# A change to a kernel

A Trainium2 kernel in Tile for eight cores. Each change is traced through the code before it is run; then its result is given, and at the end why.

## The inputs

From the reference program:

~~~python
D_MODEL = 1024
BATCH = 1
SEQ = 512
DEPTH = 1
ROPE_THETA = 10000.0
NORM_EPS = 1e-6
GN_EPS = 1e-5
RET_HEADS = 4
RET_DK = 64
RET_DV = 128
RET_CHUNK = 128
NSA_HEADS = 8
NSA_KV_HEADS = 2
NSA_DK = 64
NSA_GROUP = NSA_HEADS // NSA_KV_HEADS
CMP_BLOCK = 32
CMP_STRIDE = 16
CMP_HID = 256
SLC_BLOCK = 64
SLC_TOPK = 16
SLC_LOCAL = 2
WINDOW = 512
NSA_QBLOCK = 128
SEL_BIG = 1e9
NEG = -1e30
D_RET = RET_HEADS * RET_DV
D_NSA = NSA_HEADS * NSA_DK
D_MIX = D_RET + D_NSA
RET_QK = RET_HEADS * RET_DK
NSA_KV = NSA_KV_HEADS * NSA_DK
NSA_GATES = 3 * NSA_HEADS
SPLITS = [RET_QK, RET_QK, D_RET, D_RET, D_NSA] + [NSA_KV] * 6 + [NSA_GATES]
IN_COLS = sum(SPLITS)
D_FF = 2816
CONV_WIDTH = 3
kernel_name = 'hybrid_retention_nsa_convffn_sandwich'
_drawn_inputs = setup_float32
def setup_float32(seed: int = 0) -> dict:
    key = jax.random.key(0)
    ks = jax.random.split(key, 20)
    L = DEPTH
    def nrm(k, shape, scale):
        return jax.random.normal(k, shape, jnp.float32) * scale
    def gain(k, shape):
        return 1.0 + 0.02 * jax.random.normal(k, shape, jnp.float32)
    return {
        'x': nrm(ks[0], (BATCH, SEQ, D_MODEL), 1.0),
        'norm_mix_pre': gain(ks[1], (L, D_MODEL)),
        'w_in': nrm(ks[2], (L, D_MODEL, IN_COLS), D_MODEL ** -0.5),
        'ret_gn_w': gain(ks[3], (L, D_RET)),
        'cmp_k_pos': nrm(ks[4], (L, CMP_BLOCK, NSA_DK), 0.02),
        'cmp_k_w1': nrm(ks[5], (L, CMP_BLOCK * NSA_DK, CMP_HID), (CMP_BLOCK * NSA_DK) ** -0.5),
        'cmp_k_w2': nrm(ks[6], (L, CMP_HID, NSA_DK), CMP_HID ** -0.5),
        'cmp_v_pos': nrm(ks[7], (L, CMP_BLOCK, NSA_DK), 0.02),
        'cmp_v_w1': nrm(ks[8], (L, CMP_BLOCK * NSA_DK, CMP_HID), (CMP_BLOCK * NSA_DK) ** -0.5),
        'cmp_v_w2': nrm(ks[9], (L, CMP_HID, NSA_DK), CMP_HID ** -0.5),
        'w_out': nrm(ks[10], (L, D_MIX, D_MODEL), D_MIX ** -0.5),
        'norm_mix_post': gain(ks[11], (L, D_MODEL)),
        'norm_ffn_pre': gain(ks[12], (L, D_MODEL)),
        'ffn_w_up': nrm(ks[13], (L, D_MODEL, 2 * D_FF), D_MODEL ** -0.5),
        'ffn_conv': nrm(ks[14], (L, CONV_WIDTH, 2 * D_FF), CONV_WIDTH ** -0.5),
        'ffn_w_down': nrm(ks[15], (L, D_FF, D_MODEL), D_FF ** -0.5),
        'norm_ffn_post': gain(ks[16], (L, D_MODEL)),
    }
def setup_float32(seed=0):
    import zlib
    import numpy as np
    out = dict(_drawn_inputs(seed))
    spreads = {}
    factors = {'ret_gn_w': 3.929,
     'cmp_k_pos': 64.0,
     'cmp_v_pos': 6.579,
     'norm_mix_post': 3.439,
     'norm_ffn_pre': 3.483,
     'norm_ffn_post': 17.482}
    for name, (base, spread) in spreads.items():
        noise = np.random.default_rng([zlib.crc32(name.encode()), seed]).standard_normal(out[name].shape)
        drawn = base * np.exp(spread * noise) if base else spread * noise
        out[name] = __import__('jax').numpy.asarray(drawn.astype(out[name].dtype))
    for name, factor in factors.items():
        out[name] = (out[name] * factor).astype(out[name].dtype)
    return out
def setup_inputs():
    return {k: jnp.asarray(v).astype(jnp.bfloat16) for k, v in setup_float32(0).items()}
~~~

## The kernel

This version passes the check below. Parts that the changes do not touch are left out, as marked.

~~~python
# ... lines 1 to 3 stand in the diff
from concourse import mybir
BF = mybir.dt.bfloat16
F32 = mybir.dt.float32
AF = mybir.ActivationFunctionType
ALU = mybir.AluOpType
AX = mybir.AxisListType
ET = mybir.EngineType
GROUPS = [list(range(8))]
EPS = 1e-6
GN_EPS = 1e-5
NEG = -1e30
def input_shard_spec():
    r4 = ("core_b", "hbm")
    r8 = ("core_a", "core_b", "hbm")
    return {
        "cmp_k_w1": (None, r4, None),
        "cmp_v_w1": (None, r4, None),
# ... lines 21 to 26 left out
def _tables():
# ... lines 28 to 70 left out
    names = list(c)
# ... lines 72 to 76 left out
def kernel(tc, ins, outs):
    from concourse.masks import make_identity
    nc = tc.nc
    V, S, T, G = nc.vector, nc.scalar, nc.tensor, nc.gpsimd
    const_np, offs, cs_np, ret_np = _tables()
    const_d = nc.inline_tensor(const_np, name="tconst")
    cs_d = nc.inline_tensor(cs_np, name="tcs")
    ret_d = nc.inline_tensor(ret_np, name="tret")
    x = ins["x"][0]
    w_in = ins["w_in"][0].rearrange("(k p) c -> p k c", p=128)
    w_out = ins["w_out"][0]
    w_up = ins["ffn_w_up"][0].rearrange("(k p) c -> p k c", p=128)
    w_dn = ins["ffn_w_down"][0]
    out = outs[0][0]
    with (
# ... lines 92 to 98 stand in the diff
        def tpb(shape=(128, 1024)):
# ... lines 100 to 105 stand in the diff
        nw = sb.tile([8, 128], BF, name="nw")
        S.dma_start(out=nw[:], in_=ins["norm_mix_pre"][0].rearrange("(k p) -> k p", p=128))
        posw = sb.tile([8, 128], BF, name="posw")
        dmy = sb.tile([128, 2], F32, name="dmy")
        epst = sb.tile([128, 1], F32, name="epst")
        V.memset(epst[:], EPS)
        S.activation(dmy[:, 0:1], epst[:], AF.Sqrt)
        pv = V.partition_id()
        zt = sb.tile([128, 512], BF, name="zt")
        V.memset(zt[:], 0.0)
        ident = sb.tile([128, 128], BF, name="ident")
        make_identity(nc, ident[:])
        mhalf = sb.tile([128, 4], F32, name="mhalf")
        V.memset(mhalf[:], -0.5)
        one = sb.tile([128, 128], BF, name="one")
        V.memset(one[:], 1.0)
        cst = sb.tile([128, const_np.shape[1]], BF, name="cst")
        def C(nm, rows=128):
            o, n = offs[nm]
            return cst[0:rows, o:o + n]
        pid = nc.sync.partition_id()
        g = pid // 4
        b = (pid // 2) % 2
        p = pid % 2
        rh = pid // 2
        h0 = g * 4 + p * 2 + b
        h1 = g * 4 + p * 2 + 1 - b
        wq = sb.tile([128, 8, 128], BF, name="wq")
        wkk = sb.tile([128, 8, 64], BF, name="wkk")
        wr = sb.tile([128, 8, 128], BF, name="wr")
        wc = sb.tile([128, 8, 128], BF, name="wc")
        wt = sb.tile([128, 8, 195], BF, name="wt")
        wg = sb.tile([128, 8, 24], BF, name="wg")
        def wload(dst, off, n=64):
            nc.sync.dma_start(out=dst, in_=w_in[:, :, bass.ds(off, n)])
        wload(wc[:, :, 0:64], g * 64 + 2048)
# ... lines 142 to 155 stand in the diff
        rcs = sb.tile([128, 2, 512], BF, name="rcs")
        nc.sync.dma_start(
            out=rcs[:], in_=ret_d[bass.ds(rh, 1), :, :].rearrange("o p (a t) -> p (o a) t", a=2)
        )
        wload(wg[:], 2816, 24)
        wload(wt[:, :, 0:64], b * 256 + g * 64 + 2432)
        wload(wt[:, :, 64:128], pid * 64 + 512)
        wload(wt[:, :, 131:195], pid * 64 + 1024)
        w2 = sb.tile([128, 2, 2, 64], BF, name="w2")
        nc.sync.dma_start(out=w2[:, 0], in_=ins["cmp_k_w2"][0].rearrange("(m p) c -> p m c", p=128))
        nc.sync.dma_start(out=w2[:, 1], in_=ins["cmp_v_w2"][0].rearrange("(m p) c -> p m c", p=128))
        gn = sb.tile([128, 1], BF, name="gn")
# ... lines 168 to 174 stand in the diff
            nc.sync.dma_start(out=cw[:, 0, 0:352], in_=ins["ffn_conv"][0][:, bass.ds(pid * 352, 352)])
            nc.sync.dma_start(out=cw[:, 1, 0:352], in_=ins["ffn_conv"][0][:, bass.ds(pid * 352 + 2816, 352)])
            for hf in range(2):
                nc.sync.dma_start(out=xo[64 * hf:64 * hf + 64], in_=x[bass.ds(pid * 64, 64), 512 * hf:512 * hf + 512])
                wbv = wb[64 * hf:64 * hf + 64]
                for j, nm in enumerate(("norm_mix_post", "norm_ffn_pre", "norm_ffn_post")):
# ... lines 181 to 192 stand in the diff
                T.matmul(wm[:], zt[:, 0:128], zt[:], start=True, stop=True)
        warm(5)
        nwp = tpb((128, 16))
        T.transpose(nwp[:, 0:8], nw[:], ident[0:8, 0:8])
        nwT = sb.tile([128, 8], F32, name="nwT")
        V.tensor_copy(nwT[:], nwp[:, 0:8])
        ss = sb.tile([128, 4], F32, name="ss")
        hT = sb.tile([128, 8, 512], BF, name="hT", tag="h8")
        def sumsq(i, e):
            junk = wk.tile([128, 1024], BF, name="junk", tag="cv0")
            if e is S:
                S.activation(junk[:], x_sb[:, i], AF.Square, accum_out=ss[:, i:i + 1])
            else:
                e.scalar_tensor_tensor(
# ... lines 207 to 214 stand in the diff
                tv = tp[:].rearrange("p (k t) -> p k t", k=4)
                for i in (2 * h, 2 * h + 1):
                    for k in range(4):
                        T.transpose(tv[:, k, 128 * (i - 2 * h):128 * (i - 2 * h + 1)],
                                    x_sb[:, i, 128 * (4 * kb + k):128 * (4 * kb + k + 1)], ident[:])
# ... lines 220 to 231 stand in the diff
                T.matmul(pt[0:n, :], w[:, k, :], hT[:, k, :], start=(k == 0), stop=(k == 7))
            return pt
        def xcopy(pt, n):
            xb = wk.tile([128, 512], BF, name="xb", tag="xb")
            S.copy(xb[0:n], pt[0:n, :])
            return xb
        def ropeab(xb, n, tab):
            ab = wk.tile([128, 2, 512], BF, name="ab", tag="cv1")
# ... lines 240 to 246 stand in the diff
        V.reciprocal(rs[:], rs[:])
        rsb = sb.tile([128, 4], BF, name="rsb")
        V.tensor_copy(rsb[:], rs[:])
        dg = sb.tile([128, 4, 128], BF, name="dg")
        V.tensor_tensor(out=dg[:], in0=ident[:].unsqueeze(1).to_broadcast([128, 4, 128]),
                        in1=rsb[:].unsqueeze(2).to_broadcast([128, 4, 128]), op=ALU.mult)
# ... lines 253 to 258 stand in the diff
        V.tensor_copy(posT[:], ppos[:])
        V.tensor_copy(rbc[:], rp[:])
        pk_ = proj(wkk, 64)
        kvc = sb.tile([128, 512], BF, name="kvc")
        V.tensor_mul(kvc[:], pc_[:], rbc[:])
        blk = sb.tile([128, 8, 31], BF, name="blk")
        kv16 = kvc[:].rearrange("p (n l) -> p n l", l=16)
        n0 = V.snap((pv // 2) % 2)
        l0 = V.snap((pv % 2) * 8)
        V.tensor_tensor(
            out=blk[:].rearrange("p l n -> p n l"),
            in0=kv16[:, bass.ds(n0, 31), bass.ds(l0, 8)],
            in1=posT[:].unsqueeze(1).to_broadcast([128, 31, 8]), op=ALU.add,
        )
        csr = sb.tile([128, 2, 512], BF, name="csr")
        V.tensor_mul(csr[:], cs[:], rbc[:].unsqueeze(1).to_broadcast([128, 2, 512]))
        rcr = sb.tile([128, 2, 512], BF, name="rcr")
# ... lines 276 to 282 stand in the diff
            for l in range(8):
                T.matmul(hk[:, 31 * m:31 * m + 31], w1[0:64, l, 128 * m:128 * m + 128], blk[0:64, l, :],
# ... lines 285 to 300 stand in the diff
            nc.sync.dma_start(out=wo[:, 4 * q:4 * q + 4], in_=w_out[512 * q:512 * q + 512, :].rearrange("(k p) c -> p k c", p=128))
        wu = sb.tile([128, 8, 2, 352], BF, name="wu")
        G.tensor_copy(wu[0:1, 0:8:4, :, 0:1], hpart[0:1, 0:1].unsqueeze(1).unsqueeze(1).to_broadcast([1, 2, 2, 1]))
        for hf in range(2):
            for s in range(2):
                nc.sync.dma_start(
                    out=wu[:, 4 * hf:4 * hf + 4, s],
                    in_=w_up[:, 4 * hf:4 * hf + 4, bass.ds(pid * 352 + 2816 * s, 352)],
                )
        wd = sb.tile([128, 3, 8, 1024], BF, name="wd")
        widths = (128, 128, 96)
        def wdload(j, q):
            n = widths[j]
            nc.sync.dma_start(
                out=wd[0:n, j, 4 * q:4 * q + 4],
                in_=w_dn.rearrange("(r f) c -> f r c", r=8)[128 * j:128 * j + n, 4 * q:4 * q + 4, :],
# ... lines 317 to 322 stand in the diff
        T.matmul(pr[:], C("idup", 64), abk[0:64, 0], start=True, stop=False)
        T.matmul(pr[:], C("rdup", 64), abk[0:64, 1], start=False, stop=True)
        S.copy(kT[:], pr[:])
        abq = ropeab(xbq, 128, csr)
        prr = proj(wr, 128, ks=range(4))
        pr = mm()
        T.matmul(pr[:], ident[:], abq[:, 0], start=True, stop=False)
        T.matmul(pr[:], C("r2"), abq[:, 1], start=False, stop=True)
        S.activation(qT[:], pr[:], AF.Copy, scale=0.125)
        proj(wr, 128, prr, range(4, 8))
        vNR = sb.tile([128, 4, 128], BF, name="vNR")
        vN = vNR[:, :, 0:64]
        vR = vNR[:, :, 64:128]
# ... lines 336 to 341 stand in the diff
            for ii in range(2):
                i = 2 * h + ii
                for k in range(8):
                    T.matmul(pw[:, ii], hT[:, k, 128 * i:128 * i + 128], wt[:, k, :], start=(k == 0), stop=(k == 7))
            return pw
        def tokevac(h, pw):
            sl = slice(2 * h, 2 * h + 2)
            rsl = rs[:, sl].unsqueeze(2)
            V.tensor_mul(gr[:, sl], pw[:, :, 128:195], rsl.to_broadcast([128, 2, 67]))
            V.tensor_mul(vNR[:, sl], pw[:, :, 0:128], rsl.to_broadcast([128, 2, 128]))
            S.activation(gth[:, sl], gr[:, sl], AF.Tanh, scale=0.5)
            V.scalar_tensor_tensor(out=sg[:, sl], in0=gth[:, sl, 3:67], scalar=1.0, in1=gr[:, sl, 3:67],
                                   op0=ALU.add, op1=ALU.mult)
        negm = sb.tile([128, 4, 2], F32, name="negm")
        rsum = sb.tile([128, 4, 2], F32, name="rsum")
        sviews, pbs, pTs = {}, {}, {}
        def scores01():
            scs = [ob(), ob()]
            for h in range(2):
                T.matmul(scs[h][:, 0:384], ident[:], C("m01"), start=True, stop=False, skip_group_check=True)
            for i, o in ((0, 0), (1, 128)):
                for h in range(2):
                    hs = slice(64 * h, 64 * h + 64)
# ... lines 365 to 368 left out
        def scores(i):
            L = 128 * (i + 1)
            scs = [mm(), mm()]
            for h in range(2):
                hs = slice(64 * h, 64 * h + 64)
                T.matmul(scs[h][:, 0:L], qT[hs, 128 * i:L], kT[hs, 0:L], start=True, stop=False, skip_group_check=True)
            for h in range(2):
                T.matmul(scs[h][:, 128 * i:L], ident[:], C("m1"), start=False, stop=True, skip_group_check=True)
            sviews[i] = [scs[h][:, 0:L] for h in range(2)]
        def soft(i):
            pb = sb.tile([128, 2, 128 * (i + 1)], BF, name=f"pb{i}")
            pbs[i] = pb
            for h in range(2):
                V.tensor_reduce(out=negm[:, i, h:h + 1], in_=sviews[i][h], axis=AX.X, op=ALU.max, negate=True)
            for h in range(2):
                S.activation(pb[:, h], sviews[i][h], AF.Exp, bias=negm[:, i, h:h + 1], accum_out=rsum[:, i, h:h + 1])
        def ptrans(i):
            L = 128 * (i + 1)
            tp = tpb()
            tv = tp[:, 0:2 * L].rearrange("p (h k) -> p h k", h=2)
            for h in range(2):
                for j in range(i + 1):
                    T.transpose(tv[:, h, 128 * j:128 * j + 128], pbs[i][:, h, 128 * j:128 * j + 128], ident[:])
            pT = sb.tile([128, 2, L], BF, name=f"pT{i}")
            V.tensor_copy(pT[:], tv)
            pTs[i] = pT
        def pvmm(i):
# ... lines 396 to 403 stand in the diff
        abr = ropeab(xbr, 128, rcr)
        scores(2)
        tokevac(0, pw0)
        pr = mm()
        T.matmul(pr[:], ident[:], abr[:, 0], start=True, stop=False)
        T.matmul(pr[:], C("r2"), abr[:, 1], start=False, stop=True)
        rqT = sb.tile([64, 512], BF, name="rqT")
        rkT = sb.tile([64, 512], BF, name="rkT")
        S.copy(rkT[:], pr[64:128, :])
        S.copy(rqT[:], pr[0:64, :])
        soft(2)
        pw1 = tokproj(1)
        hx = sb.tile([128, 4, 31], F32, name="hx")
        g4 = V.snap((pv // 4) * 4)
        V.tensor_reduce(out=hx[:].rearrange("p a n -> p (a n)"), in_=hall[:, bass.ds(g4, 4), :].rearrange("p r c -> p c r"),
                        axis=AX.X, op=ALU.add)
# ... lines 420 to 423 left out
        V.tensor_scalar(out=hu[:], in0=hu[:], scalar1=0.044715, scalar2=1.0, op0=ALU.mult, op1=ALU.add)
        V.tensor_mul(hu[:], hu[:], hx[:])
        S.activation(hu[:], hu[:], AF.Tanh, scale=0.7978845608028654)
        tokevac(1, pw1)
        gat = sb.tile([128, 4, 3], F32, name="gat")
        V.tensor_scalar(out=gat[:], in0=gth[:, :, 0:3], scalar1=0.5, scalar2=0.5, op0=ALU.mult, op1=ALU.add)
        V.scalar_tensor_tensor(out=hid[:, :, 0:31], in0=hu[:], scalar=1.0, in1=hx[:], op0=ALU.add, op1=ALU.mult)
# ... lines 431 to 435 left out
        oNv = oN[:].rearrange("p (i h d) -> p i h d", i=4, h=2)
        oRC = ob()
        oR = oRC[:, 0:256].rearrange("p (i d) -> p i d", i=4)
        oC = oRC[:, 256:512].rearrange("p (i d) -> p i d", i=4)
        pd = mm()
# ... lines 441 to 444 left out
        V.tensor_mul(ad[:], pd[:].rearrange("p (i k) -> p i k", i=4), C("tri").unsqueeze(1).to_broadcast([128, 4, 128]))
        pa = mm()
# ... lines 447 to 452 left out
        pc = mm()
# ... lines 454 to 456 left out
        cb = mm()
# ... lines 458 to 462 left out
            T.matmul(pv_, hid[:, 2 + m, :], w2[:, 1, m, :], start=(m == 0), stop=(m == 1))
        kab = sb.tile([64, 2, 32], BF, name="kab")
        V.tensor_mul(kab[:, 0], pk, C("ccos", 64))
        V.tensor_mul(kab[:, 1], pk, C("csin", 64))
        vc = sb.tile([32, 64], BF, name="vc")
        S.activation(vc[:], pv_, AF.Copy, scale=0.5)
        aidx = {(0, 1): 0, (0, 2): 1, (0, 3): 2, (1, 2): 3, (1, 3): 4, (2, 3): 5}
        for i in range(4):
            for j in range(i):
                T.matmul(oR[:, i], ao[:, aidx[(j, i)]], vR[:, j], start=(j == 0), stop=False)
            T.matmul(oR[:, i], ad[:, i], vR[:, i], start=(i == 0), stop=True)
        T.matmul(pk2, ident[0:64, 0:64], kab[:, 0], start=True, stop=False)
        T.matmul(pk2, C("r2", 64)[:, 0:64], kab[:, 1], start=False, stop=True)
        kcT = sb.tile([64, 32], BF, name="kcT")
        S.activation(kcT[:], pk2, AF.Copy, scale=0.5)
# ... lines 478 to 491 stand in the diff
        for i in range(4):
            T.matmul(pscv[:, i], qT[0:64, 128 * i:128 * i + 128], kcT[:], start=False, stop=True, skip_group_check=True)
        pvmm(2)
        cm = sb.tile([128, 4], F32, name="cm")
        V.tensor_reduce(out=cm[:], in_=pscv, axis=AX.X, op=ALU.max)
        cx = sb.tile([128, 4, 32], F32, name="cx")
# ... lines 498 to 503 stand in the diff
        for i in range(4):
# ... lines 505 to 533 stand in the diff
        pm = combine(sx[:], 1)
        m3 = sb.tile([128, 1], F32, name="m3")
# ... lines 536 to 600 stand in the diff
        rsumT = sb.tile([128, 4, 64], BF, name="rsumT")
        rr2 = rcvR[:].rearrange("p (k o) t -> p k o t", o=2)
        V.tensor_add(rsumT[:], rr2[:, :, 0], rr2[:, :, 1])
        for k in range(4):
            for hf in range(2):
                T.matmul(res[64 * hf:64 * hf + 64, :], rsumT[:, k], wo[:, k, 512 * hf:512 * hf + 512],
                         start=False, stop=False, skip_group_check=True)
        rn = rcvN[:].rearrange("p (g b q) t -> p g b q t", g=2, b=2)
        V.tensor_add(ysum[:].rearrange("p (g q) t -> p g q t", g=2), rn[:, :, 0], rn[:, :, 1])
        for k in range(4):
            for hf in range(2):
                T.matmul(res[64 * hf:64 * hf + 64, :], ysum[:, k], wo[:, 4 + k, 512 * hf:512 * hf + 512],
                         start=False, stop=(k == 3), skip_group_check=True)
        s3 = sb.tile([128, 3], F32, name="s3")
        sq = wk.tile([128, 512], BF, name="sq", tag="xb")
# ... lines 616 to 618 left out
        sq = wk.tile([128, 512], BF, name="sq", tag="xb")
        S.activation(sq[:], mw[:], AF.Square, accum_out=s3[:, 1:2])
        jx = wk.tile([128, 512], BF, name="jx", tag="xb")
        V.scalar_tensor_tensor(out=jx[:], in0=mw[:], scalar=2.0, in1=xo[:], op0=ALU.mult, op1=ALU.mult,
                               accum_out=s3[:, 2:3])
        Aw = sb.tile([128, 512], BF, name="Aw")
        G.tensor_tensor(out=Aw[:], in0=mw[:], in1=wb[:, 1], op=ALU.mult)
        pm = combine(s3[:], 3)
        pms = sb.tile([128, 2], F32, name="pms")
        V.tensor_copy(pms[:], pm[:, 1:3])
        ra = rsqrt(pm[:, 0:1], "a")
        u = sb.tile([128, 1], F32, name="u")
        V.scalar_tensor_tensor(out=u[:], in0=pms[:, 0:1], scalar=ra[:], in1=pms[:, 1:2], op0=ALU.mult, op1=ALU.add)
        V.scalar_tensor_tensor(out=u[:], in0=u[:], scalar=ra[:], in1=m3[:], op0=ALU.mult, op1=ALU.add)
        V.tensor_scalar(out=u[:], in0=u[:], scalar1=EPS, scalar2=None, op0=ALU.max)
        rb = rsqrt(u[:], "b", bias=False)
        S.activation(dmy[:, 1:2], epst[:], AF.Gelu_apprx_tanh)
        dgb = sb.tile([128, 2, 128], BF, name="dgb")
        V.tensor_scalar(out=dgb[:, 1], in0=ident[:], scalar1=rb[:], scalar2=None, op0=ALU.mult)
        V.tensor_scalar(out=dgb[:, 0], in0=ident[:], scalar1=rb[:], scalar2=ra[:], op0=ALU.mult, op1=ALU.mult)
        ph = mm()
        for k in range(4):
# ... lines 641 to 671 stand in the diff
            n = widths[j]
            for kq in range(4):
                m = 4 * (kq % 2) + 2 * q + kq // 2
                T.matmul(pu[0:n, :].rearrange("p (r t) -> p r t", r=8), wu[:, m, s, 128 * j:128 * j + n],
                         h2x[q][:, :, kq, :], start=(q == 0 and kq == 0), stop=(q == 1 and kq == 3))
# ... lines 677 to 700 stand in the diff
            for R in range(8):
                for hf in range(2):
                    T.matmul(res2[64 * hf:64 * hf + 64, :], rcvF[0:n, j, R], wd[0:n, j, R, 512 * hf:512 * hf + 512],
                             start=False, stop=(j == 2 and R == 7), skip_group_check=True)
        for j in range(2):
            for s in range(2):
                pus[j, s] = mm()
                up_mm(pus[j, s], j, s, 0)
        up(0)
        up(1)
        up(2)
        down(0)
        down(1)
        S.activation(dmy[:, 0:1], epst[:], AF.Sqrt)
        down(2)
        sc_ = sb.tile([128, 1], F32, name="sc_")
        sq = wk.tile([128, 512], BF, name="sq", tag="xb")
        S.activation(sq[:], res2[:], AF.Square, accum_out=sc_[:])
        fw = sb.tile([128, 512], F32, name="fw")
        V.tensor_mul(fw[:], res2[:], wb[:, 2])
        pm = combine(sc_[:], 1)
# ... lines 722 to 732 stand in the diff
~~~

## The check

Each version is built for the chip and then run in the instruction-level simulator with its race detector on. The run must end, and the outputs must be finite and agree with the reference within bounds. A version can fail by a data race, a semaphore race, a deadlock, NaN or inf, wrong values, a read of memory that it has not written, or a refusal by the build. The simulator fills memory that was never written with NaN and refuses most reads of bytes that still belong to an earlier tile. Tile gives a tile its slot at its first write; tiles of one tag take their slots in the order in which the code first writes them, while other ready work may be reordered; a deadlock over slots is found when the kernel is built.

## Change 1, to the kernel above

~~~diff
--- before.py
+++ after.py
@@ -1,3 +1,4 @@
+from contextlib import ExitStack
 import numpy as np
 import ml_dtypes
 import concourse.bass as bass
@@ -92,7 +93,8 @@
         tc.sbuf_pool(name="sb", bufs=1) as sb,
         tc.sbuf_pool(name="wk", bufs=2) as wk,
         tc.tile_pool(name="ps", bufs=1, space=bass.MemoryType.PSUM) as ps,
-        tc.manual_schedule(engines={ET.PE, ET.Activation, ET.DVE}),
+        tc.manual_schedule(engines={ET.PE, ET.Activation, ET.DVE, ET.Pool}),
+        ExitStack() as es,
     ):
         def mm(dt=F32, shape=(128, 512)):
             return ps.tile(list(shape), dt, name="mm", tag="mm", bufs=4)
@@ -100,6 +102,25 @@
             return ps.tile(list(shape), BF, name="tp", tag="tp", bufs=2)
         def ob(shape=(128, 512)):
             return ps.tile(list(shape), F32, name="ob", tag="ob", bufs=2)
+        hall = sb.tile([128, 8, 124], BF, name="hall")
+        stall = sb.tile([128, 8, 24], F32, name="stall")
+        rcvR = sb.tile([128, 8, 64], BF, name="rcvR")
+        rcvN = sb.tile([128, 8, 64], BF, name="rcvN")
+        h2x = [sb.tile([128, 8, 4, 64], BF, name=f"h2a{q}") for q in range(2)]
+        rcvF = sb.tile([128, 3, 8, 64], BF, name="rcvF")
+        cc = es.enter_context(tc.collective(
+            replica_groups=GROUPS, sems=9,
+            shared_outs=[hall[:], stall[:], rcvR[:], rcvN[:], h2x[0][:], h2x[1][:], rcvF[:]],
+        ))
+        sems = list(cc.sems)
+        def gather(dst, src):
+            sem = sems.pop()
+            cc.wait_inc(sem, cc.remote_dma_broadcast_einops(dst, src, remote_sem=sem, repeat="R p f -> S p R f"),
+                        acquire=[dst])
+        def a2a(snd, rcv):
+            sem = sems.pop()
+            cc.wait_inc(sem, cc.remote_dma_broadcast_einops(rcv, snd, remote_sem=sem, rearrange="R p S f -> S p R f"),
+                        acquire=[rcv])
         x_sb = sb.tile([128, 4, 1024], BF, name="x_sb", tag="x8")
         for i in range(4):
             nc.sync.dma_start(out=x_sb[:, i], in_=x[128 * i:128 * (i + 1), :])
@@ -142,14 +163,14 @@
         wload(wc[:, :, 64:128], g * 64 + 2176)
         nc.sync.dma_start(out=posw[:, 0:64], in_=ins["cmp_k_pos"][0])
         nc.sync.dma_start(out=posw[:, 64:128], in_=ins["cmp_v_pos"][0])
+        w1 = sb.tile([128, 8, 256], BF, name="w1")
+        nc.sync.dma_start(out=w1[0:64], in_=ins["cmp_k_w1"][0].rearrange("(l d) h -> d l h", d=64))
+        nc.sync.dma_start(out=w1[64:128], in_=ins["cmp_v_w1"][0].rearrange("(l d) h -> d l h", d=64))
         wload(wkk[:], b * 256 + g * 64 + 2304)
         cs = sb.tile([128, 2, 512], BF, name="cs")
         nc.sync.dma_start(out=cs[:], in_=cs_d[:, :].rearrange("p (a t) -> p a t", a=2))
         wload(wq[:, :, 0:64], h0 * 64 + 1536)
         wload(wq[:, :, 64:128], h1 * 64 + 1536)
-        w1 = sb.tile([128, 8, 256], BF, name="w1")
-        nc.sync.dma_start(out=w1[0:64], in_=ins["cmp_k_w1"][0].rearrange("(l d) h -> d l h", d=64))
-        nc.sync.dma_start(out=w1[64:128], in_=ins["cmp_v_w1"][0].rearrange("(l d) h -> d l h", d=64))
         nc.sync.dma_start(out=cst[:], in_=const_d[:, :])
         wload(wr[:, :, 0:64], rh * 64)
         wload(wr[:, :, 64:128], rh * 64 + 256)
@@ -168,7 +189,6 @@
         for hf in range(2):
             nc.sync.dma_start(out=gn[64 * hf:64 * hf + 64], in_=ins["ret_gn_w"][0].rearrange("(p o) -> p o", o=1))
         cw = sb.tile([3, 2, 384], BF, name="cw")
-        G.memset(cw[:], 0.0)
         xo = sb.tile([128, 512], BF, name="xo")
         wb = sb.tile([128, 3, 512], BF, name="wb")
         def late_loads():
@@ -181,12 +201,6 @@
                     nc.sync.dma_start(
                         out=wbv[:, j], in_=ins[nm][0:1, 512 * hf:512 * hf + 512].to_broadcast([64, 512]),
                     )
-        pg = G.partition_id()
-        gg = (pg // 4) * 4 + (pg % 2) * 2
-        gb = (pg // 2) % 2
-        goffs = [(gb + 1) * 8 + gg + gb, (gb + 1) * 8 + gg + 1 - gb, gg + gb]
-        for j, go in enumerate(goffs):
-            G.tensor_copy(wt[:, :, 128 + j:129 + j], wg[:, :, bass.ds(go, 1)])
         def warm(n):
             wm = mm()
             for _ in range(n):
@@ -207,8 +221,13 @@
                     out=junk[:], in0=x_sb[:, i], scalar=1.0, in1=x_sb[:, i],
                     op0=ALU.mult, op1=ALU.mult, accum_out=ss[:, i:i + 1],
                 )
-        sumsq(0, S)
-        sumsq(1, V)
+        sumsq(0, G)
+        sumsq(1, S)
+        sumsq(2, G)
+        sumsq(3, S)
+        G.memset(cw[:], 0.0)
+        y2 = sb.tile([128, 4, 2, 64], BF, name="y2")
+        G.memset(y2[:], 0.0)
         for h in range(2):
             for kb in range(2):
                 tp = tpb() if h == 0 else mm(BF, (128, 1024))
@@ -220,12 +239,10 @@
                 for k in range(4):
                     kk = 4 * kb + k
                     dst = hT[:, kk, 256 * h:256 * h + 256]
-                    if k < 2 or (k == 2 and kb == 0 and h == 1):
+                    if k < 2 or (k == 2 and (kb == 0 or h == 1)):
                         V.tensor_scalar(out=dst, in0=tv[:, k], scalar1=nwT[:, kk:kk + 1], scalar2=None, op0=ALU.mult)
                     else:
                         S.activation(dst, tv[:, k], AF.Copy, scale=nwT[:, kk:kk + 1])
-        sumsq(2, V)
-        sumsq(3, S)
         def proj(w, n, pt=None, ks=range(8)):
             pt = mm() if pt is None else pt
             for k in ks:
@@ -240,7 +257,6 @@
             V.tensor_mul(ab[0:n, 0], xb[0:n], tab[0:n, 0])
             V.tensor_mul(ab[0:n, 1], xb[0:n], tab[0:n, 1])
             return ab
-        pc_ = proj(wc, 128)
         rs = sb.tile([128, 4], F32, name="rs")
         S.activation(rs[:], ss[:], AF.Sqrt, bias=epst[:], scale=1.0 / 1024)
         S.activation(dmy[:, 1:2], epst[:], AF.Exp)
@@ -253,6 +269,7 @@
         ppos = tpb((128, 8))
         T.transpose(ppos[:], posw[:], ident[0:8, 0:8])
         posT = sb.tile([128, 8], BF, name="posT")
+        pc_ = proj(wc, 128)
         rp = mm()
         T.matmul(rp[:], one[:], dg[:].rearrange("p i t -> p (i t)"), start=True, stop=True)
         rbc = sb.tile([128, 512], BF, name="rbc")
@@ -276,7 +293,6 @@
         G.tensor_tensor(out=rcr[:], in0=rcs[:], in1=rbc[:].unsqueeze(1).to_broadcast([128, 2, 512]), op=ALU.mult)
         xbk = xcopy(pk_, 64)
         abk = ropeab(xbk, 64, csr)
-        pq = proj(wq, 128)
         hk = mm()
         hv = mm()
         for m in range(2):
@@ -285,16 +301,12 @@
                          start=(l == 0), stop=(l == 7))
                 T.matmul(hv[:, 31 * m:31 * m + 31], w1[64:128, l, 128 * m:128 * m + 128], blk[64:128, l, :],
                          start=(l == 0), stop=(l == 7))
-        xbq = xcopy(pq, 128)
         hpart = sb.tile([128, 124], BF, name="hpart")
         S.copy(hpart[:, 0:62], hk[:, 0:62])
         S.copy(hpart[:, 62:124], hv[:, 0:62])
-        hall = sb.tile([128, 8, 124], BF, name="hall")
-        with tc.collective(replica_groups=GROUPS, shared_outs=[hall[:]], sems=1) as cc:
-            (rv_,) = cc.sems
-            inc = cc.remote_dma_broadcast_einops(hall[:], hpart[:], remote_sem=rv_, repeat="R p f -> S p R f")
-            cc.wait_inc(rv_, inc, acquire=[hall[:]])
-        late_loads()
+        gather(hall[:], hpart[:])
+        pq = proj(wq, 128)
+        xbq = xcopy(pq, 128)
         wo = sb.tile([128, 8, 1024], BF, name="wo")
         G.tensor_copy(wo[0:1, 0:8:4, 0:1], hpart[0:1, 0:1].unsqueeze(1).to_broadcast([1, 2, 1]))
         for q in range(2):
@@ -317,6 +329,9 @@
             )
         def gate(dst, src):
             G.tensor_copy(dst, src.to_broadcast(list(dst.shape)))
+        gate(wd[0:1, 0, 0:1, 0:1], hpart[0:1, 0:1].unsqueeze(1))
+        wdload(0, 0)
+        late_loads()
         qT = sb.tile([128, 512], BF, name="qT")
         kT = sb.tile([128, 512], BF, name="kT")
         pr = mm()
@@ -336,6 +351,12 @@
         gr = sb.tile([128, 4, 67], F32, name="gr")
         gth = sb.tile([128, 4, 67], F32, name="gth")
         sg = sb.tile([128, 4, 64], BF, name="sg")
+        gg = (pv // 4) * 4 + (pv % 2) * 2
+        gb = (pv // 2) % 2
+        def gatecols():
+            goffs = [(gb + 1) * 8 + gg + gb, (gb + 1) * 8 + gg + 1 - gb, gg + gb]
+            for j, go in enumerate(goffs):
+                V.tensor_copy(wt[:, :, 128 + j:129 + j], wg[:, :, bass.ds(V.snap(go), 1)])
         def tokproj(h):
             pt = mm()
             pw = pt[:, 0:390].rearrange("p (i c) -> p i c", i=2)
@@ -396,8 +417,24 @@
             for h in range(2):
                 for j in range(i + 1):
                     T.matmul(oNv[:, i, h], pTs[i][:, h, 128 * j:128 * j + 128], vN[:, j], start=(j == 0), stop=(j == i))
+        blk2 = sb.tile([128, 128], F32, name="blk2")
+        for hf in range(2):
+            r = slice(64 * hf, 64 * hf + 64)
+            G.tensor_scalar(out=blk2[r].rearrange("p (a q) -> p a q", a=2),
+                            in0=ident[r, r].unsqueeze(1).to_broadcast([64, 2, 64]), scalar1=1.0 / 1024, scalar2=None, op0=ALU.mult)
+        def combine(s_, n):
+            pm = mm()
+            T.matmul(pm[:, 0:n], blk2[:], s_, start=True, stop=True)
+            return pm
+        def rsqrt(src, nm, bias=True):
+            sd = sb.tile([128, 1], F32, name=f"sd{nm}")
+            S.activation(sd[:], src, AF.Sqrt, bias=epst[:] if bias else 0.0)
+            rr = sb.tile([128, 1], F32, name=f"rr{nm}")
+            V.reciprocal(rr[:], sd[:])
+            return rr
         scores01()
         xbr = xcopy(prr, 128)
+        gatecols()
         soft(0)
         pw0 = tokproj(0)
         soft(1)
@@ -478,14 +515,8 @@
         st = sb.tile([128, 4, 6], F32, name="st")
         for i in range(4):
             V.bn_stats(out=st[:, i], in_=oR[:, i])
-        stall = sb.tile([128, 8, 24], F32, name="stall")
-        with tc.collective(replica_groups=GROUPS, shared_outs=[stall[:]], sems=1) as cc:
-            (rv_,) = cc.sems
-            inc = cc.remote_dma_broadcast_einops(
-                stall[:], st[:].rearrange("p i s -> p (i s)"), remote_sem=rv_, repeat="R p f -> S p R f")
-            cc.wait_inc(rv_, inc, acquire=[stall[:]])
-        gate(wd[0:1, 0, 0:8:4, 0:1], stall[0:1, 0:1, 0:1])
-        wdload(0, 0)
+        gather(stall[:], st[:].rearrange("p i s -> p (i s)"))
+        gate(wd[0:1, 0, 4:5, 0:1], stall[0:1, 0:1, 0:1])
         wdload(0, 1)
         pscv = psc.rearrange("p (i n) -> p i n", i=4)
         T.matmul(psc, ident[:], C("mc"), start=True, stop=False, skip_group_check=True)
@@ -498,6 +529,9 @@
         V.tensor_tensor(out=cx[:], in0=pscv, in1=cm[:].unsqueeze(2).to_broadcast([128, 4, 32]), op=ALU.subtract)
         ce = sb.tile([128, 4, 32], BF, name="ce")
         S.activation(ce[:], cx[:], AF.Exp)
+        r2_ = V.snap((pv // 2) * 2)
+        mv = sb.tile([128, 4, 2], F32, name="mv")
+        st2 = sb.tile([128, 4, 2, 6], F32, name="st2")
         ptrans(3)
         V.tensor_mul(ce[:], ce[:], C("ok").rearrange("p (i n) -> p i n", i=4))
         tp = tpb((32, 512))
@@ -505,29 +539,64 @@
             T.transpose(tp[:, 128 * i:128 * i + 128], ce[:, i], ident[:])
         pcT = sb.tile([32, 512], BF, name="pcT")
         S.copy(pcT[:], tp[:])
+        V.tensor_copy(st2[:].rearrange("p i r s -> p r i s"),
+                      stall[:, bass.ds(r2_, 2), :].rearrange("p r (i s) -> p r i s", i=4))
+        for i in range(4):
+            V.bn_aggr(out=mv[:, i], in_=st2[:, i].rearrange("p r s -> p (r s)"))
+        grs = sb.tile([128, 4], F32, name="grs")
+        gnf = sb.tile([128, 1], F32, name="gnf")
+        G.tensor_scalar(out=grs[:], in0=mv[:, :, 1], scalar1=GN_EPS, scalar2=None, op0=ALU.add)
+        G.tensor_tensor(out=grs[:], in0=grs[:], in1=mhalf[:, 0:4], op=ALU.pow)
+        G.tensor_scalar(out=gnf[:], in0=gn[:], scalar1=0.5, scalar2=None, op0=ALU.mult)
+        for i in range(4):
+            T.matmul(oC[:, i], pcT[:, 128 * i:128 * i + 128], vc[:], start=True, stop=True)
         pvmm(3)
         csum = sb.tile([128, 4], F32, name="csum")
         V.tensor_reduce(out=csum[:], in_=ce[:], axis=AX.X, op=ALU.add)
         V.tensor_scalar(out=csum[:], in0=csum[:], scalar1=1e-30, scalar2=None, op0=ALU.max)
         V.reciprocal(csum[:], csum[:])
         V.tensor_mul(csum[:], csum[:], gat[:, :, 2])
-        for i in range(4):
-            T.matmul(oC[:, i], pcT[:, 128 * i:128 * i + 128], vc[:], start=True, stop=True)
-        blk2 = sb.tile([128, 128], F32, name="blk2")
-        for hf in range(2):
-            r = slice(64 * hf, 64 * hf + 64)
-            G.tensor_scalar(out=blk2[r].rearrange("p (a q) -> p a q", a=2),
-                            in0=ident[r, r].unsqueeze(1).to_broadcast([64, 2, 64]), scalar1=1.0 / 1024, scalar2=None, op0=ALU.mult)
-        def combine(s_, n):
-            pm = mm()
-            T.matmul(pm[:, 0:n], blk2[:], s_, start=True, stop=True)
-            return pm
-        def rsqrt(src, nm, bias=True):
-            sd = sb.tile([128, 1], F32, name=f"sd{nm}")
-            S.activation(sd[:], src, AF.Sqrt, bias=epst[:] if bias else 0.0)
-            rr = sb.tile([128, 1], F32, name=f"rr{nm}")
-            V.reciprocal(rr[:], sd[:])
-            return rr
+        coef = sb.tile([128, 4, 2], F32, name="coef")
+        V.reciprocal(coef[:], rsum[:])
+        V.tensor_mul(coef[:], coef[:], gat[:, :, 0:2])
+        y0 = sb.tile([128, 4, 64], F32, name="y0")
+        yo = sb.tile([128, 4, 64], BF, name="yo")
+        for i in range(4):
+            S.activation(y0[:, i], oNv[:, i, 0], AF.Copy, scale=coef[:, i, 0:1])
+        for i in range(4):
+            S.activation(yo[:, i], oNv[:, i, 1], AF.Copy, scale=coef[:, i, 1:2])
+        yr = sb.tile([128, 4, 64], F32, name="yr")
+        for i in range(4):
+            V.scalar_tensor_tensor(out=yr[:, i], in0=oR[:, i], scalar=mv[:, i, 0:1], in1=sg[:, i],
+                                   op0=ALU.subtract, op1=ALU.mult)
+        bc = lambda c: c.unsqueeze(2).to_broadcast([128, 4, 64])
+        p1 = V.snap(pv % 2)
+        V.tensor_mul(y2[:, :, bass.ds(p1, 1), :].rearrange("p i o d -> p i (o d)"), yr[:], bc(grs[:]))
+        yT = sb.tile([128, 2, 8, 64], BF, name="yT")
+        tp = tpb((128, 512))
+        for i in range(4):
+            T.transpose(tp[:, 128 * i:128 * i + 128], y2[:, i].rearrange("p h d -> p (h d)"), ident[:])
+        S.activation(yT[:, 1].rearrange("p s t -> p (s t)"), tp[:], AF.Copy, scale=gnf[:])
+        a2a(yT[:, 1], rcvR[:])
+        y1 = sb.tile([128, 4, 2, 64], BF, name="y1")
+        s0 = V.snap((pv // 2) % 2)
+        s1 = V.snap(1 - (pv // 2) % 2)
+        yc = sb.tile([128, 4, 64], F32, name="yc")
+        V.tensor_mul(yc[:], oC, bc(csum[:]))
+        V.tensor_copy(y1[:, :, bass.ds(s1, 1), :].rearrange("p i o d -> p i (o d)"), yo[:])
+        V.tensor_add(y1[:, :, bass.ds(s0, 1), :].rearrange("p i o d -> p i (o d)"), yc[:], y0[:])
+        tp = tpb((128, 512))
+        for i in range(4):
+            T.transpose(tp[:, 128 * i:128 * i + 128], y1[:, i].rearrange("p h d -> p (h d)"), ident[:])
+        V.tensor_copy(yT[:, 0].rearrange("p s t -> p (s t)"), tp[:])
+        a2a(yT[:, 0], rcvN[:])
+        tp = tpb((128, 24))
+        cwT = sb.tile([128, 6, 3], F32, name="cwT")
+        tpv = tp[:].rearrange("p (j w) -> p j w", j=6)
+        for q in range(6):
+            T.transpose(tpv[:, q, 0:3], cw[:, q // 3, 128 * (q % 3):128 * (q % 3) + 128], ident[0:3, 0:3])
+        warm(5)
+        V.tensor_copy(cwT[:], tpv[:, :, 0:3])
         sx = sb.tile([128, 1], F32, name="sx")
         jx = wk.tile([128, 512], BF, name="jx", tag="xb")
         V.scalar_tensor_tensor(out=jx[:], in0=xo[:], scalar=1.0, in1=xo[:], op0=ALU.mult, op1=ALU.mult, accum_out=sx[:])
@@ -536,65 +605,12 @@
         V.tensor_scalar(out=m3[:], in0=pm[:, 0:1], scalar1=EPS, scalar2=None, op0=ALU.add)
         Bw = sb.tile([128, 512], BF, name="Bw")
         G.tensor_tensor(out=Bw[:], in0=xo[:], in1=wb[:, 1], op=ALU.mult)
-        tp = tpb((128, 24))
-        cwT = sb.tile([128, 6, 3], F32, name="cwT")
-        tpv = tp[:].rearrange("p (j w) -> p j w", j=6)
-        for q in range(6):
-            T.transpose(tpv[:, q, 0:3], cw[:, q // 3, 128 * (q % 3):128 * (q % 3) + 128], ident[0:3, 0:3])
-        r2_ = V.snap((pv // 2) * 2)
-        mv = sb.tile([128, 4, 2], F32, name="mv")
-        st2 = sb.tile([128, 4, 2, 6], F32, name="st2")
-        V.tensor_copy(st2[:].rearrange("p i r s -> p r i s"),
-                      stall[:, bass.ds(r2_, 2), :].rearrange("p r (i s) -> p r i s", i=4))
-        for i in range(4):
-            V.bn_aggr(out=mv[:, i], in_=st2[:, i].rearrange("p r s -> p (r s)"))
-        grs = sb.tile([128, 4], F32, name="grs")
-        G.tensor_scalar(out=grs[:], in0=mv[:, :, 1], scalar1=GN_EPS, scalar2=None, op0=ALU.add)
-        G.tensor_tensor(out=grs[:], in0=grs[:], in1=mhalf[:, 0:4], op=ALU.pow)
-        gnf = sb.tile([128, 1], F32, name="gnf")
-        G.tensor_scalar(out=gnf[:], in0=gn[:], scalar1=0.5, scalar2=None, op0=ALU.mult)
-        yr = sb.tile([128, 4, 64], F32, name="yr")
-        for i in range(4):
-            V.scalar_tensor_tensor(out=yr[:, i], in0=oR[:, i], scalar=mv[:, i, 0:1], in1=sg[:, i],
-                                   op0=ALU.subtract, op1=ALU.mult)
-        coef = sb.tile([128, 4, 2], F32, name="coef")
-        V.reciprocal(coef[:], rsum[:])
-        V.tensor_mul(coef[:], coef[:], gat[:, :, 0:2])
-        y1 = sb.tile([128, 4, 2, 64], BF, name="y1")
-        s0 = V.snap((pv // 2) % 2)
-        s1 = V.snap(1 - (pv // 2) % 2)
-        bc = lambda c: c.unsqueeze(2).to_broadcast([128, 4, 64])
-        y2 = sb.tile([128, 4, 2, 64], BF, name="y2")
-        G.memset(y2[:], 0.0)
-        p1 = V.snap(pv % 2)
-        V.tensor_mul(y2[:, :, bass.ds(p1, 1), :].rearrange("p i o d -> p i (o d)"), yr[:], bc(grs[:]))
-        def a2a(snd, rcv):
-            with tc.collective(replica_groups=GROUPS, shared_outs=[rcv], sems=1) as cc:
-                (rv_,) = cc.sems
-                inc = cc.remote_dma_broadcast_einops(rcv, snd, remote_sem=rv_, rearrange="R p S f -> S p R f")
-                cc.wait_inc(rv_, inc, acquire=[rcv])
-        yT = sb.tile([128, 2, 8, 64], BF, name="yT")
-        rcvR = sb.tile([128, 8, 64], BF, name="rcvR")
-        rcvN = sb.tile([128, 8, 64], BF, name="rcvN")
-        tp = tpb((128, 512))
-        for i in range(4):
-            T.transpose(tp[:, 128 * i:128 * i + 128], y2[:, i].rearrange("p h d -> p (h d)"), ident[:])
-        S.activation(yT[:, 1].rearrange("p s t -> p (s t)"), tp[:], AF.Copy, scale=gnf[:])
-        a2a(yT[:, 1], rcvR[:])
-        V.tensor_mul(y1[:, :, bass.ds(s1, 1), :].rearrange("p i o d -> p i (o d)"), oNv[:, :, 1], bc(coef[:, :, 1]))
-        y0 = sb.tile([128, 4, 64], F32, name="y0")
-        V.tensor_mul(y0[:], oNv[:, :, 0], bc(coef[:, :, 0]))
-        yc = sb.tile([128, 4, 64], F32, name="yc")
-        V.tensor_mul(yc[:], oC, bc(csum[:]))
-        V.tensor_add(y1[:, :, bass.ds(s0, 1), :].rearrange("p i o d -> p i (o d)"), yc[:], y0[:])
-        tp = tpb((128, 512))
-        for i in range(4):
-            T.transpose(tp[:, 128 * i:128 * i + 128], y1[:, i].rearrange("p h d -> p (h d)"), ident[:])
-        V.tensor_copy(yT[:, 0].rearrange("p s t -> p (s t)"), tp[:])
-        a2a(yT[:, 0], rcvN[:])
-        V.tensor_copy(cwT[:], tpv[:, :, 0:3])
+        gate(wd[0:1, 1, 0:8:4, 0:1], rcvN[0:1, 0:1, 0:1])
+        gate(wd[0:1, 2, 0:1, 0:1], rcvN[0:1, 0:1, 0:1])
+        wdload(1, 0)
+        wdload(1, 1)
+        wdload(2, 0)
         S.activation(dmy[:, 0:1], epst[:], AF.Sqrt)
-        warm(8)
         ysum = sb.tile([128, 4, 64], BF, name="ysum")
         res = ob()
         T.matmul(res[:], zt[:, 0:128], zt[:], start=True, stop=False, skip_group_check=True)
@@ -641,31 +657,19 @@
             ksl = slice(128 * k, 128 * k + 128)
             T.matmul(ph[:, ksl], Bw[:, ksl], dgb[:, 1], start=True, stop=False)
             T.matmul(ph[:, ksl], Aw[:, ksl], dgb[:, 0], start=False, stop=True)
-        h2x = []
         for q in range(2):
             h2 = sb.tile([128, 256], BF, name=f"h2{q}")
             if q == 0:
                 V.tensor_copy(h2[:], ph[:, 0:256])
             else:
                 S.copy(h2[:], ph[:, 256:512])
-            h2a = sb.tile([128, 8, 4, 64], BF, name=f"h2a{q}")
-            h2x.append(h2a)
-            with tc.collective(replica_groups=GROUPS, shared_outs=[h2a[:]], sems=1) as cc:
-                (rv_,) = cc.sems
-                inc = cc.remote_dma_broadcast_einops(
-                    h2a[:].rearrange("p r m t -> p r (m t)"), h2[:], remote_sem=rv_, repeat="R p f -> S p R f")
-                cc.wait_inc(rv_, inc, acquire=[h2a[:]])
+            gather(h2x[q][:].rearrange("p r m t -> p r (m t)"), h2[:])
         x2 = sb.tile([128, 512], F32, name="x2")
         V.scalar_tensor_tensor(out=x2[:], in0=mw[:], scalar=ra[:], in1=xo[:], op0=ALU.mult, op1=ALU.add)
         warm(8)
-        gate(wd[0:1, 1, 0:8:4, 0:1], h2x[1][0:1, 0, 0:1, 0:1])
-        gate(wd[0:1, 2, 0:8:4, 0:1], h2x[1][0:1, 0, 0:1, 0:1])
-        wdload(1, 0)
-        wdload(1, 1)
-        wdload(2, 0)
+        gate(wd[0:1, 2, 4:5, 0:1], h2x[1][0:1, 0, 0:1, 0:1])
         wdload(2, 1)
         aT = sb.tile([128, 3, 8, 64], BF, name="aT")
-        rcvF = sb.tile([128, 3, 8, 64], BF, name="rcvF")
         res2 = ob()
         T.matmul(res2[:], zt[:, 0:128], zt[:], start=True, stop=False, skip_group_check=True)
         def up_mm(pu, j, s, q):
@@ -677,24 +681,34 @@
         pus = {}
         def up(j):
             n = widths[j]
-            cs_ = []
             for s in range(2):
                 if (j, s) not in pus:
                     pus[j, s] = mm()
                     up_mm(pus[j, s], j, s, 0)
                 pu = pus[j, s]
                 up_mm(pu, j, s, 1)
-                cv = wk.tile([128, 512], F32, name=f"cv{s}", tag=f"cv{s}")
                 q = 3 * s + j
-                S.activation(cv[0:n], pu[0:n, :], AF.Copy, scale=cwT[0:n, q, 2:3])
-                V.scalar_tensor_tensor(out=cv[0:n, 1:512], in0=pu[0:n, 0:511], scalar=cwT[0:n, q, 1:2],
-                                       in1=cv[0:n, 1:512], op0=ALU.mult, op1=ALU.add)
-                V.scalar_tensor_tensor(out=cv[0:n, 2:512], in0=pu[0:n, 0:510], scalar=cwT[0:n, q, 0:1],
-                                       in1=cv[0:n, 2:512], op0=ALU.mult, op1=ALU.add)
-                cs_.append(cv)
-            ge = wk.tile([128, 512], F32, name="ge")
-            S.activation(ge[0:n], cs_[0][0:n], AF.Gelu_apprx_tanh)
-            V.tensor_mul(aT[0:n, j].rearrange("p s t -> p (s t)"), ge[0:n], cs_[1][0:n])
+                tap = lambda w_: cwT[0:n, q, w_:w_ + 1]
+                if s == 1 and j < 2:
+                    cv = wk.tile([128, 512], BF, name="cvv", tag="ge")
+                    t1 = wk.tile([128, 512], BF, name="t1", tag="xb")
+                    t0 = wk.tile([128, 512], BF, name="t0", tag="xb")
+                    S.activation(cv[0:n], pu[0:n, :], AF.Copy, scale=tap(2))
+                    S.activation(t1[0:n, 1:512], pu[0:n, 0:511], AF.Copy, scale=tap(1))
+                    V.tensor_add(cv[0:n, 1:512], cv[0:n, 1:512], t1[0:n, 1:512])
+                    S.activation(t0[0:n, 2:512], pu[0:n, 0:510], AF.Copy, scale=tap(0))
+                    V.tensor_add(cv[0:n, 2:512], cv[0:n, 2:512], t0[0:n, 2:512])
+                else:
+                    cv = wk.tile([128, 512], F32, name=f"cv{s}", tag=f"cv{s}")
+                    S.activation(cv[0:n], pu[0:n, :], AF.Copy, scale=tap(2))
+                    V.scalar_tensor_tensor(out=cv[0:n, 1:512], in0=pu[0:n, 0:511], scalar=tap(1),
+                                           in1=cv[0:n, 1:512], op0=ALU.mult, op1=ALU.add)
+                    V.scalar_tensor_tensor(out=cv[0:n, 2:512], in0=pu[0:n, 0:510], scalar=tap(0),
+                                           in1=cv[0:n, 2:512], op0=ALU.mult, op1=ALU.add)
+                if s == 0:
+                    ge = wk.tile([128, 512], BF, name="ge", tag="ge")
+                    S.activation(ge[0:n], cv[0:n], AF.Gelu_apprx_tanh)
+            V.tensor_mul(aT[0:n, j].rearrange("p s t -> p (s t)"), ge[0:n], cv[0:n])
             a2a(aT[0:n, j], rcvF[0:n, j])
         def down(j):
             n = widths[j]
@@ -722,11 +736,12 @@
         rc = rsqrt(pm[:, 0:1], "c")
         fo = sb.tile([128, 512], BF, name="fo")
         V.scalar_tensor_tensor(out=fo[:], in0=fw[:], scalar=rc[:], in1=x2[:], op0=ALU.mult, op1=ALU.add)
+        es.close()
         fa = sb.tile([128, 8, 512], BF, name="fa", tag="x8")
-        with tc.collective(replica_groups=GROUPS, shared_outs=[fa[:]], sems=1) as cc:
-            (rv_,) = cc.sems
-            inc = cc.remote_dma_broadcast_einops(fa[:], fo[:], remote_sem=rv_, repeat="R p f -> S p R f")
-            cc.wait_inc(rv_, inc, acquire=[fa[:]])
+        with tc.collective(replica_groups=GROUPS, shared_outs=[fa[:]], sems=1) as cf:
+            (rv_,) = cf.sems
+            inc = cf.remote_dma_broadcast_einops(fa[:], fo[:], remote_sem=rv_, repeat="R p f -> S p R f")
+            cf.wait_inc(rv_, inc, acquire=[fa[:]])
         for hf in range(2):
             nc.sync.dma_start(out=out.rearrange("(r t) c -> t r c", t=64)[:, :, 512 * hf:512 * hf + 512],
                               in_=fa[64 * hf:64 * hf + 64])
~~~

### Trace

1. Hunks in order.
- `ExitStack` import; `ET.Pool` joins `manual_schedule`; `es` added.
- `hall`, `stall`, `rcvR`, `rcvN`, `h2x`, `rcvF` allocated early; one collective with `sems=9`; helpers `gather`, `a2a`.
- `w1` loads moved up; `cw` memset and gate-column copies moved, the copies from Pool to DVE.
- `sumsq` on G, S, G, S (tag `cv0`); `y2` memset early; evacuation split altered.
- `pc_`, `pq` reordered (tag `mm`); `late_loads` after `wdload(0, 0)`; new `wd` gates.
- `blk2`, `combine`, `rsqrt` moved up; mixer tail reordered; `yo` added; `cwT` later.
- `wdload(1, *)`, `wdload(2, 0)` gated on `rcvN`; `h2x` gathers; conv branch with `cvv`, `t1`, `t0` and tag `ge`; `es.close()` before `fa`.

2. Semaphore count. `gather` and `a2a` each run `sems.pop()`. Calls: hall, stall, rcvR, rcvN, h2x[0], h2x[1], then `up(0..2)` gives three: 2+2+2+3 = 9. The list ends exactly empty. No semaphore serves two transfers, so no wait can be met by another transfer's increments.

3. Could a peer write into a receive buffer too early, now that the per-transfer collectives are gone? The removed blocks each had an entry handshake and a `wait_inc`. The `wait_inc` remains in the helpers, with `acquire=[dst]` in `gather` and `acquire=[rcv]` in `a2a`. The handshake is now the one entry, naming all seven buffers in `shared_outs`. Each buffer is an untagged `sb` tile with its own name, and each region is received once: `rcvF[0:n, j]` for j = 0, 1, 2 is disjoint. Nothing local writes them, so an early arrival overwrites nothing.

4. Coverage. `rcvF[96:128, 2]` stays unwritten, but `down(2)` reads `rcvF[0:n, j, R]` with n = 96. For `h2x`, the acquired view `p r (m t)` names the same 8·256 elements that `up_mm` reads through `h2x[q][:, :, kq, :]`.

5. `es.close()` comes after `fo`, whose inputs go through `down(2)`, which needs `rcvF`. The last semaphore has therefore been consumed by data on which `fo` depends. `fa` still has its own collective and handshake, so its reuse of the `x_sb` slot keeps its guard.

6. Pool in program order: can it form a cycle? From the two sumsq on, the sequence is two sumsq, two memsets, `rcr`, hall send, `wo`/`wu`/`wd` gates, `blk2`, stall send, stall gate, `grs`/`gnf`, two a2a, `Bw`, rcvN gates, `Aw`, h2 sends, the `h2x[1]` gate, three a2a into `rcvF` and the `fa` collective. The first stall gate waits for peers' `st`, and no peer's `st` needs anything later on Pool. `Bw` waits for `xo` and `wb`, loaded by `late_loads` behind gates that need only `hpart`. The rcvN gate waits for all eight a2a sends, which every core issues before its own gate. `h2x[1]` is gated after its send. Every arrow points backward.

7. Pool operands. `sumsq(0, G)` reads `x_sb` and writes `junk` and `ss`, all SBUF. `grs` reads `mv`, `blk2` reads `ident`, gates read SBUF tiles; no PSUM is touched. `scalar_tensor_tensor` with `accum_out` on Pool is new. The Trainium skill does not say whether Pool takes that form; it describes an accumulator for VectorE and ScalarE. This remains an open build risk. The sum goes to fp32 `ss`, so precision is not the issue.

8. `junk` in tag `cv0`, two slots: junk0 (G), junk1 (S), junk2 (G) and junk3 (S) are first written in that order, and junk2 and junk3 need only slots that earlier ones have released. `ss` columns 0 to 3 are all written before `rs` reads them.

9. `wt` columns 128 to 130: is every writer ahead of `tokproj(0)`? `gatecols()` precedes `pw0 = tokproj(0)`. The largest offset is 8·2 + 6 + 1 = 23 within 24. `pv` belongs to V, and `V.snap` makes register values on the engine that uses them.

10. `mm` with four slots, the tiles in order from `wm`: wm, two transposes, `pc_`, `rp`, `pk_`, `hk`, `hv`, `pq`. `hv` needs one free slot: `rp` is released by the `rbc` copy and `pc_` by the `kvc` multiply, both of which precede `blk`, and `hv` reads `blk` anyway. `pq` needs one more, and with `rp` and `pc_` both released there is one for it. No slot waits on its own successor.

11. The oRC bank holds `oR` and `oC`. The `oC` matmuls use `start=True`, which, by the PSUM page of the Trainium skill, clears bits over the bank and keeps the data. `oR` finished accumulating earlier, so the later `yr` read sees the values. The same-bank engine accesses (PE against `bn_stats` or `yr`) are serialized by Tile.

12. `y0` and `yo`: ScalarE reads `oNv[:, i, h]` with a `[128,1]` scale `coef[:, i, h:h+1]`, the same product as before. `pvmm(3)` writes i = 3 beforehand in trace order. `coef` is computed before both. `yo` goes to slot s1 of `y1`, `yc + y0` to s0, so both halves are written before the transposes. `y2` is zeroed by Pool before the p1 half is multiplied in; both writes are in the same tile and traced in that order.

13. `tp` with two slots: y2, y1, cw. The third needs one of the two released, and the y2 tile is released by the ScalarE `yT` copy, which sits ahead of everything waiting on it. `cw` is zeroed, then loaded, then transposed. `res = ob()` needs `oN` or `oRC` released, and their readers all come earlier.

14. `wd` gates. `wd[0:1, 0, 0:1, 0:1]` is [1,1,1], matching `hpart[0:1,0:1].unsqueeze(1)`. The row-4 gate from `stall` is [1,1,1], the `0:8:4` gate from `rcvN` broadcasts to [1,2,1]. All six load halves occur: (0,0), (0,1), (1,0), (1,1), (2,0), (2,1).

15. Conv branch. j = 0: `ge` takes one `ge` slot, `cvv` the other; the final multiply frees both. j = 1 reuses them; j = 2 uses `ge` and fp32 `cv1`. `t1` and `t0` fill the two `xb` slots; j = 1's `t1` waits for the V add of j = 0, which is ahead on V. Column ranges: `t1` writes and reads 1:512, `t0` 2:512, so no unwritten column is read. At the multiply `cv` is the s = 1 tile. S waits on V only for the two s = 0 taps, and V waits on S only backward.

16. Values and space. Tap products and `ge` are now bf16, feeding `aT`, which was bf16 already; the rounding added is of that size. `ge` shrinks by 1 KiB in each of two slots and `yo` adds 512 B, so space does not grow.

17. Weighing. No race, cycle, stale read or wrong formula appears. The riskiest new access is remote writing into buffers under one handshake; it is closed by `shared_outs=[hall[:], ..., rcvF[:]]` over dedicated tiles and by one semaphore per transfer. The remaining doubt is a build refusal of the Pool accumulator form, which no printed line settles. The forecast is a pass.

Verdict before the run: it passes the check (chance of passing: 72 in 100).

### Result

The version was refused by the build.

~~~text
ValueError: I-192: Engine Pool is invalid for TensorScalarPtr instruction. Must be DVE. A scalar_tensor_tensor runs only on the Vector engine (DVE), and the compiler refuses the program. Use nc.vector.scalar_tensor_tensor
~~~

## Trying a fix

The message refuses a `scalar_tensor_tensor` issued on Pool: the instruction, named `TensorScalarPtr`, must be on DVE. `sumsq` sends every engine other than `S` to `e.scalar_tensor_tensor(`, and change 1 calls `sumsq(0, G)` and `sumsq(2, G)`. Those are the two offending calls; step 7 left this form open as a build risk. The other printed Pool work uses `tensor_tensor`, `tensor_scalar` with immediates, `tensor_copy` and `memset`, forms the passing kernel already issued there. A repair must fill `ss` columns 0 and 2, most simply on an engine that takes a fused square and sum. Passing `V` keeps the helper, its fp32 sums and the early place before the transposes; a Pool multiply would still need a separate reduction. `S` keeps columns 1 and 3.

~~~diff
--- before.py
+++ after.py
@@ -222,7 +222,7 @@
                     op0=ALU.mult, op1=ALU.mult, accum_out=ss[:, i:i + 1],
                 )
-        sumsq(0, G)
+        sumsq(0, V)
         sumsq(1, S)
-        sumsq(2, G)
+        sumsq(2, V)
         sumsq(3, S)
         G.memset(cw[:], 0.0)
~~~

Both calls now issue the form that the passing kernel used on the Vector engine, so I-192 has no printed source left. The four `junk` tiles still share the two slots of `cv0`, and each wait points backward. V waits only for `x_sb` loads before its evacuations, so no cycle arises. All four `ss` columns precede `rs`. The build stopped early, so the shared collective or the reordered tail may still hide a fault; that is the main doubt. Chance of passing: 76 in 100.

The patched version passed the check.

The run confirms that moving `sumsq` 0 and 2 to `V` cures the refusal, and the rest of the change passes with it; the patched version was not run on a chip. It gives up Pool's share of the squares, which now stand on V ahead of the evacuations. The forecast's "V waits only for `x_sb` loads" is false: the earlier copy into `nwT` also waits for the transpose into `nwp`. No other printed place needs mending.

## Why change 1 failed

The rule comes from the build: a `scalar_tensor_tensor` is accepted on the Vector engine alone, wherever its operands lie. In `sumsq` only `e is S` takes the activation, and every other engine falls into the `else` branch. Before the change the callers were `S` and `V` only, so that branch was always issued on Vector.

On a chip. The build refuses this version, so no program exists and nothing reaches a chip.

The trace in hindsight. Step 7 reached the right line and let it go as "an open build risk", and step 17 forecast a pass over that open question. Both narrowed the doubt to the accumulator form, whereas the message refuses the whole instruction on Pool.

The printed code gave a hint: every `scalar_tensor_tensor` outside `sumsq` is called on `V`, while the other printed compute calls on `G` are `tensor_tensor`, `tensor_scalar`, `tensor_copy` and `memset`. That does not prove the refusal, but it weighs against an untried engine.

Step 5's "whose inputs go through `down(2)`" is too wide: `x2` is made before the feed-forward part and does not. `fw` and `rc` do, which is enough for the step's conclusion.

Step 16's "Tap products" is too wide: only the `s == 1 and j < 2` branch writes them to bf16 tiles, and the `else` branch keeps `cv` in fp32.

Step 15's "S waits on V only for the two s = 0 taps" is false, and the step contradicts it itself: S also waits for V to release slots, as when `t1` of j = 1 needs the `xb` slot that a `V.tensor_add` of j = 0 reads, or a new tile of tag `ge` needs a slot that the previous `V.tensor_mul` into `aT` reads. These waits are on earlier V work, so they form no cycle, and the patched version builds and passes.

To carry over. When a change moves an operation to another engine, follow the engine argument into the helper and check that exact instruction for that engine. `scalar_tensor_tensor` is accepted on Vector only, so an engine choice that is still open should hold down the chance of passing.
